# A change to a kernel

A Trainium2 kernel in Tile. Each change is traced through the code before it is run; then its result is given, and at the end why.

## The inputs

From the reference program:

~~~python
D_MODEL = 1024
BATCH = 1
SEQ = 256
DEPTH = 2
GRID_W = 64
CTX_LEN = 256
CHUNK = 128
GM_HEADS = 4
GM_HD = 64
GM_W = GM_HEADS * GM_HD
ATT_HEADS = 8
KV_HEADS = 2
HEAD_DIM = 64
Q_PER_KV = ATT_HEADS // KV_HEADS
ATT_W = ATT_HEADS * HEAD_DIM
KV_W = KV_HEADS * HEAD_DIM
WINDOW = 128
ROPE_BASE = 10000.0
SSM_HEADS = 4
SSM_HD = 64
SSM_W = SSM_HEADS * SSM_HD
SSM_GROUPS = 2
SSM_STATE = 128
BC_W = SSM_GROUPS * SSM_STATE
CONV_K = 5
XBC_W = SSM_W + 2 * BC_W
MIX_W = GM_W + ATT_W + SSM_W
IN_SIZES = (GM_W, GM_W, ATT_W, KV_W, KV_W, SSM_W, XBC_W, 2 * SSM_HEADS)
IN_W = 2 * GM_W + ATT_W + 2 * KV_W + SSM_W + XBC_W + 2 * SSM_HEADS
D_FF = 2816
N_EXPERTS = 8
TOP_K = 2
N_DENSE = (DEPTH + 1) // 2
N_MOE = DEPTH // 2
EPS = 1e-6
kernel_name = "hybrid_parallel_mixer_dit_trunk"
~~~

The reference program's inputs, by name, type and shape:

~~~text
x: float32 [1, 256, 1024]
c: float32 [1, 1024]
ctx: float32 [1, 256, 1024]
c_ctx: float32 [1024]
w_mod: float32 [2, 1024, 6144]
b_mod: float32 [2, 6144]
norm1_g: float32 [2, 1024]
norm2_g: float32 [2, 1024]
w_in: float32 [2, 1024, 2312]
w_out: float32 [2, 1024, 1024]
gm_v_g: float32 [2, 256]
gm_ws: float32 [2, 4, 128, 128]
gm_bs: float32 [2, 4, 128]
att_q_g: float32 [2, 64]
att_k_g: float32 [2, 64]
att_sink: float32 [2, 8]
ssm_conv_w: float32 [2, 5, 768]
ssm_conv_b: float32 [2, 768]
ssm_dt_bias: float32 [2, 2, 4]
ssm_a_log: float32 [2, 2, 4]
ssm_d: float32 [2, 4]
ssm_norm_g: float32 [2, 256]
ffn_w_gate: float32 [1, 1024, 2816]
ffn_w_up: float32 [1, 1024, 2816]
ffn_w_down: float32 [1, 2816, 1024]
moe_router: float32 [1, 1024, 8]
moe_w_gate: float32 [1, 8, 1024, 2816]
moe_w_up: float32 [1, 8, 1024, 2816]
moe_w_down: float32 [1, 8, 2816, 1024]
~~~

## The kernel

This version passes the check below. Parts that the changes do not touch are left out, as marked.

~~~python
import contextlib
from contextlib import ExitStack
import numpy as np
import concourse.bass as bass
import concourse.tile as tile
from concourse import mybir
F32 = mybir.dt.float32
F32R = mybir.dt.float32r
I32 = mybir.dt.int32
U32 = mybir.dt.uint32
AF = mybir.ActivationFunctionType
ALU = mybir.AluOpType
AX = mybir.AxisListType.X
PSUM = bass.MemoryType.PSUM
P = 128
D = 1024
KB = D // P
# ... lines 18 to 24 left out
NCH = NFB // 2
EPS = 1e-6
NEG = -1e30
CONV_K = 5
# ... lines 29 to 37 left out
PARAMS = {}
NPARAM = 0
for _n, _w in (("b_mod", 2 * 48), ("g1", 2 * KB), ("g2", 2 * KB), ("conv_w", 2 * 6 * CONV_K), ("conv_b", 2 * 6),
               ("qg", 2), ("kg", 2), ("ssm_d", 2 * 2), ("ssm_g", 2 * 2), ("dt_bias", 2 * 8), ("a_log", 2 * 8),
               ("sink", 2 * 8)):
    PARAMS[_n] = (NPARAM, _w)
    NPARAM += _w
# ... lines 45 to 72 left out
    row, col = (t // 64).astype(f32), (t % 64).astype(f32)
# ... lines 74 to 83 left out
def pack(inp):
# ... lines 85 to 98 left out
    par = np.zeros((P, NPARAM), f32)
# ... lines 100 to 111 left out
    for n, src in (("dt_bias", "ssm_dt_bias"), ("a_log", "ssm_a_log"), ("sink", "att_sink")):
        put(n, np.broadcast_to(a[src].reshape(1, 16), (P, 16)))
    o["params"] = par
# ... lines 115 to 134 left out
    gu = mo[:, :, 0:2].reshape(NE, NCH, 2, P, 4, 2, 256)
    for j, n in enumerate(("moe_w_gate", "moe_w_up")):
        gu[:, :, :, :, :, j] = a[n][0].reshape(NE, 2, 4, P, NCH, 256).transpose(0, 4, 1, 3, 2, 5)
    mo[:, :, 2] = a["moe_w_down"][0].reshape(NE, NCH, 2, P, D).transpose(0, 1, 3, 2, 4).reshape(NE, NCH, P, 2048)
    assert np.shares_memory(gu, mo)
    o["moe"] = mo
    return o
class Order:
# ... lines 143 to 160 left out
    def wait(self, cond):
        self.poll()
        for _ in range(200000):
# ... lines 164 to 169 left out
    def fg(self, gen):
        for _ in gen:
# ... lines 172 to 177 left out
class Weights:
    def __init__(self, net, items, nraw, nhi):
# ... lines 180 to 184 left out
        self.raw, self.hl, self.at = {}, {}, {}
        self.land, self.ready = {}, {}
        self.queue = self.splits = 0.0
    def _load(self):
        i = self.i_load
        _, src, width, _ = self.items[i]
        net = self.net
        if isinstance(src, tuple):
            _, p, c, j = src
            src = net.d["moe"][0, c, j] if p == NE - 1 else net.d["moe"][bass.ds(net.expert(p), 1), c, j].rearrange("e p f -> p (e f)")
        pool, bufs = self.ring[self.at_ring]
        self.at_ring = (self.at_ring + 1) % len(self.ring)
        t = pool.tile([P, WW if pool is net.wp else 2048], F32, tag="raw", name="wraw", bufs=bufs)
        net.nc.sync.dma_start(t[:, :width], src)
        self.raw[i] = t
        self.at[i] = net.o.clk
# ... lines 201 to 207 left out
    def _split(self, halves=2):
        i = self.i_split
        _, _, width, split = self.items[i]
# ... lines 211 to 216 left out
        if not self.half:
            n = self.nsplit % self.nhi
            self.nsplit += 1
            pool, bufs = (net.wp, 2) if n < 2 else (net.mp, self.nhi - 2)
# ... lines 221 to 227 left out
        for h in range(self.half, min(n, self.half + halves)):
            cs = slice(width // n * h, width // n * (h + 1))
            nc.scalar.activation(hi[:, cs], t[:, cs], AF.Copy)
            nc.vector.tensor_tensor(lo[:, cs], t[:, cs], hi[:, cs].bitcast(F32), op=ALU.subtract)
# ... lines 232 to 241 left out
    def _due(self, i, need):
# ... lines 243 to 245 left out
        if not net.routed:
            return net.o.clk - self.at[i] > net.LAG
        return net.o.clk > self.land[i] and net.o.clk > self.splits - net.SPLIT / 2
    def advance(self, need=-1):
        while True:
            moved = False
            while self.i_load < len(self.items) and self.i_load - min(self.raw, default=self.i_load) < self.nraw and \
                    (self.net.routed or self.items[self.i_load][0][0] not in ("gu", "dn") or self.items[self.i_load][0][1] == NE - 1):
# ... lines 254 to 274 left out
    def done(self, n=1):
        for _ in range(n):
# ... lines 277 to 285 left out
class Net:
# ... lines 287 to 291 left out
    def dump(self, name, ap, src=slice(None)):
        if name in self.dbg:
            self.nc.sync.dma_start(self.dbg[name][:, src] if src != slice(None) else self.dbg[name], ap)
    def G(self, shape=None, dt=F32, name="g"):
        return self.gp.tile(shape or [P, 512], dt, tag="g", name=name)
    def bulk(self, name):
        return self.pp.tile([P, 512], F32, tag="b", name=name, bufs=self.nb)
    def bank(self, name="ps"):
        return self.pp.tile([P, 512], F32, tag="c", name=name, bufs=self.nc_banks)
# ... lines 301 to 304 left out
    def mm(self, out, l, r, start, stop):
        n = 1
        for x in r.shape[1:]:
            n *= x
        f = 1 if (l.dtype == F32R and n >= 256) else 4
        self.o.clk += f * max(n, 64) * 0.000422 + 0.002
        self.nc.tensor.matmul(out, l, r, start=start, stop=stop)
    def tp(self, out, src, n=P):
        self.o.clk += 0.11
        ident = self.c("ident")
        self.nc.tensor.transpose(out, src, ident if n == P else ident[0:n, 0:n])
# ... lines 316 to 319 left out
    def par(self, name, a=0, b=None):
        o, w = PARAMS[name]
        return self.params[:, o + a:o + (w if b is None else b)]
    def col(self, name, i):
        o, _ = PARAMS[name]
        return self.params[:, o + i:o + i + 1]
    def rsqrt(self, ps, scale, n):
        nc = self.nc
        v, l, e = self.G(name="rs_v"), self.G(name="rs_l"), self.G(name="rs_e")
        nc.scalar.activation(v[:, :n], ps, AF.Identity, bias=self.eps, scale=scale)
        self.act_fn(l[:, :n], v[:, :n], AF.Ln)
        self.act_fn(e[:, :n], l[:, :n], AF.Exp, scale=-0.5)
# ... lines 332 to 335 left out
    def rsqrt_narrow(self, s, scale, n):
        nc = self.nc
        v, t, e = self.small([P, n], "nv"), self.small([P, n], "nl"), self.small([P, n], "ne")
        nc.vector.tensor_scalar(v, s, scale, EPS, op0=ALU.mult, op1=ALU.add)
        self.act_fn(t, v, AF.Ln)
        self.act_fn(e, t, AF.Exp, scale=-0.5)
# ... lines 342 to 360 left out
    def split(self, hi, lo, src):
        self.nc.scalar.activation(hi, src, AF.Copy)
        self.nc.vector.tensor_tensor(lo, src, hi.bitcast(F32), op=ALU.subtract)
    def mods(self, l, ns):
        ps = self.bulk("modp")
        for i, n in enumerate(ns):
# ... lines 367 to 378 left out
        rows = self.G(name="modrows")
        self.nc.scalar.activation(rows, ps, AF.Copy)
        self.o.spawn(self.mods_end(l, ns, rows), 1)
        yield
    def mods_end(self, l, ns, rows):
        nc = self.nc
        yield 0.8
        pt = self.bank("modt")
        for j in range(4):
            self.tp(pt[:, P * j:P * j + P], rows[:, P * j:P * j + P])
        m = self.modT[l]
        src = pt.rearrange("p (b g m) -> p b m g", b=4, g=4)
        for i, n in enumerate(ns):
            nc.vector.tensor_reduce(m[:, 4 * n:4 * n + 4, :], src[:, :, 2 * i:2 * i + 2, :], axis=AX, op=ALU.add)
# ... lines 393 to 396 left out
    def norm(self, l, which, xready, halves=False):
        nc = self.nc
        ps = self.pp.tile([P, 512], F32, tag="n", name="ssq", bufs=1)
# ... lines 400 to 406 left out
        last = KB - 2 if halves else KB
        for k in range(last):
# ... lines 409 to 420 left out
        sc = None
# ... lines 422 to 426 left out
        def apply(ks, s, r):
            cs = slice(256 * s, 256 * s + 256)
            for k in ks:
                u = self.G(name="nu")
                nc.vector.scalar_tensor_tensor(u[:, cs], self.xT[k][:, cs], sc[:, k, s:s + 1], r, op0=ALU.mult, op1=ALU.mult)
                sh = m[:, a + k, s:s + 1]
                hi, lo = his[k][:, cs], los[k][:, cs]
                nc.scalar.activation(hi, u[:, cs], AF.Identity, bias=sh)
                if k % 2:
                    nc.scalar.activation(u[:, cs], u[:, cs], AF.Identity, bias=sh)
                    nc.gpsimd.tensor_tensor(lo, u[:, cs], hi.bitcast(F32), op=ALU.subtract)
                else:
                    nc.vector.scalar_tensor_tensor(lo, u[:, cs], sh, hi.bitcast(F32), op0=ALU.add, op1=ALU.subtract)
        if halves:
            for s in (1, 0):
# ... lines 442 to 444 left out
                if s == 1:
# ... lines 446 to 449 left out
                    if mods_in():
                        sc = self.scales(l, which)
            if sc is None:
                yield from until(mods_in)
                sc = self.scales(l, which)
# ... lines 455 to 466 left out
        sc = self.scales(l, which)
# ... lines 468 to 472 left out
    def scales(self, l, which):
        sc = self.small([P, KB, 2], "sc")
        gain = self.par("g1" if which == 0 else "g2", KB * l, KB * l + KB)
        self.nc.vector.scalar_tensor_tensor(sc, self.modT[l][:, 24 * which + 8:24 * which + 16, :], 1.0,
                                            gain.unsqueeze(2).to_broadcast([P, KB, 2]), op0=ALU.add, op1=ALU.mult)
        return sc
# ... lines 479 to 503 left out
    def mixer_fg(self, l):
# ... lines 505 to 508 left out
        self.gvg = self.ka.tile([P, 256], F32, tag="gvg", name="gvg")
        self.gws = self.ka.tile([P, 4, P], F32, tag="gws", name="gws")
        self.gbs = self.ka.tile([P, 2, P], F32, tag="gbs", name="gbs")
        if l == 0:
            nc.sync.dma_start(self.const[:, 2 * P:], self.d["consts"][:, 2 * P:NKEEP])
            self.consta = self.ka.tile([P, NCONST - NKEEP], F32, name="consta")
# ... lines 515 to 530 left out
        for i, it in enumerate(order):
# ... lines 532 to 539 left out
    def fg_kv(self, l, act, y0):
# ... lines 541 to 543 left out
        self.nc.scalar.activation(vraw, vps, AF.Copy)
# ... lines 545 to 555 left out
    def fg_g(self, l, act, y0):
# ... lines 557 to 559 left out
        for tp in range(2):
            g = self.G(name="gv") if tp >= y0 // CTX else None
            for i in range(2):
# ... lines 563 to 566 left out
                if g is not None:
                    nc.scalar.activation(g[:, 256 * i:256 * i + 256], ps[:, :256], AF.Copy)
# ... lines 569 to 579 left out
        if all(t is not None for t in self.xbc):
# ... lines 581 to 583 left out
    def fg_u(self, l, act, y0):
        yield from self.pair(l, 0, ("gup", "gup"), act, (y0, y0))
        self.gus = self.evac("gu", y0)
        self.o.spawn(self.gmlp_s(), 2)
    def evac(self, name, y0):
        ts = []
        for j in range(2):
            t = self.G(name=name)
            self.nc.scalar.activation(t[:, y0:], self.ps[j][:, :T - y0], AF.Copy)
# ... lines 593 to 610 left out
    def outproj(self, l):
# ... lines 612 to 615 left out
        def split():
            for i in order:
# ... lines 618 to 621 left out
                self.dump(f"mix{l}_{i}", self.mix[i][:, y0:], slice(y0, T))
# ... lines 623 to 627 left out
    def outproj_fg(self, l, his, los, order, lat_only):
        o, y0 = self.o, self.y0
        o.wait(lambda: len(his) == 8)
        if lat_only:
            self.kax.close()
            self.mk = self.pools.enter_context(self.tc.tile_pool(name="mk", bufs=1, side="right", reuse_waits="tile"))
# ... lines 634 to 636 left out
        for ch in range(4):
            w = self.w.get(("wout", l, ch))
            ps = [self.bulk("op") for _ in range(2)]
# ... lines 640 to 652 left out
    def conv(self, blk, ps, c0):
# ... lines 654 to 658 left out
        nc.scalar.activation(xp[:, s0:, 2:258], ps[:, :T - c0].rearrange("p (s t) -> p s t", t=256), AF.Copy)
        acc = self.G(name="convacc")
        av = acc.rearrange("p (s t) -> p s t", t=256)[:, s0:, :]
        o = (l * 6 + blk) * CONV_K
        mid = CONV_K // 2
        nc.scalar.activation(acc[:, c0:], ps[:, :T - c0], AF.Identity, bias=self.col("conv_b", l * 6 + blk), scale=self.col("conv_w", o + mid))
        for t in (0, 1, 3, 4):
            nc.vector.scalar_tensor_tensor(av, xp[:, s0:, t:t + 256], self.col("conv_w", o + t), av, op0=ALU.mult, op1=ALU.add)
        self.xbc[blk] = acc
    def head_norm(self, ps, n, gcol):
# ... lines 669 to 674 left out
        pm = self.bank("hms")
# ... lines 676 to 680 left out
    def rope(self, dst):
        nc = self.nc
        pr = self.bank("rot")
# ... lines 684 to 698 left out
    def make_k(self, ps):
# ... lines 700 to 707 left out
        pw = self.bank("ksw")
        self.mm(pw, self.c("swap"), t, True, True)
        kd = [self.G(name=f"kd{i}") for i in range(2)]
        for kv in range(2):
            a, b = slice(64 * kv, 64 * kv + 64), slice(64 - 64 * kv, P - 64 * kv)
            nc.vector.tensor_copy(kd[kv][a, :], t[a, :])
            nc.scalar.activation(kd[kv][b, :], pw[b, :], AF.Copy)
        yield 2.0
        self.k = kd
    def make_v(self, vraw):
        yield 1.0
        pv = self.bank("vt")
# ... lines 720 to 722 left out
        self.nc.scalar.activation(vtok, pv, AF.Copy)
        yield 1.0
        self.v = vtok
    def attention(self, b):
# ... lines 727 to 731 left out
        hs = slice(8 * l + 2 * b, 8 * l + 2 * b + 2)
        def scores(s, qb):
# ... lines 734 to 737 left out
            for h in range(2):
                ps = self.pp.tile([P, 512], F32, tag="n", name="S", bufs=1) if h == self.SN else self.bank("S")
# ... lines 740 to 750 left out
            for h in range(2):
                p = self.G(name="prob")
                self.act_fn(p[:, :nk], S[h][:, :nk], AF.Exp, bias=nm[:, h:h + 1], scale=0.125, accum_out=sm[:, h:h + 1])
# ... lines 754 to 761 left out
        def turned(s, qb, pr, PT):
            nk = 256 if s == 0 else 512
            for h in range(2):
                pt = self.bank("PTp")
                for j in range(nk // P):
                    self.tp(pt[:, P * j:P * j + P], pr[h][:, P * j:P * j + P])
                for j in range(nk // 256):
                    src = pt[:, 256 * j:256 * j + 256].rearrange("p (j q) -> p j q", q=P)
                    nc.scalar.activation(PT[h][j][:, :, qb, :], src, AF.Copy)
        def values(s, PT):
            po = self.bank("pv")
# ... lines 773 to 777 left out
            nc.scalar.activation(out[:, 256 * s:256 * s + 256], po[:, :256], AF.Copy)
        units = [(s, qb) for s in range(y0 // CTX, 2) for qb in range(2)]
        pend, PT = [], None
        for i in range(len(units) + self.AD[l]):
# ... lines 782 to 784 left out
            if i >= self.AD[l]:
                (s, qb), pr = pend.pop(0)
                if qb == 0:
                    PT = [[self.G([P, 2, 2, P], name="PT") for _ in range(s + 1)] for h in range(2)]
# ... lines 789 to 794 left out
    def gmlp_v(self, act, w, t, ps):
        whi, wlo = w
        his, los = act
        ts = slice(P * t, P * t + P)
        for k in range(KB):
            ws = slice(GD * k, GD * k + GD)
# ... lines 801 to 816 left out
    def gmlp_s(self):
# ... lines 818 to 829 left out
        for b in range(2):
            gu = gus[b]
            ps = self.bank("gs")
# ... lines 833 to 840 left out
            nc.gpsimd.tensor_tensor(o[:, y0:], o[:, y0:], gu[:, y0:], op=ALU.mult)
            self.mix[b] = o
            yield 1.0
    def ssd_dt(self, dtp):
# ... lines 845 to 849 left out
        self.act_fn(z, z, AF.Exp, scale=-1.0)
# ... lines 851 to 866 left out
        ps = self.bank("acp")
# ... lines 868 to 882 left out
    def ssd(self):
# ... lines 884 to 889 left out
        for lst, src in ((xt, 0), (bt, 2)):
            for pair in range(2):
                pt = self.bank("tok")
                for t in range(2):
                    for j in range(2):
                        tb = 2 * pair + t
                        self.tp(pt[:, 256 * t + P * j:256 * t + P * j + P], xbc[src + j][:, P * tb:P * tb + P])
                g = self.G(name="tokm")
                (nc.vector.tensor_copy(g, pt) if src else nc.scalar.activation(g, pt, AF.Copy))
# ... lines 899 to 901 left out
        def scaled(src, coef, tb, d, name):
            o = self.ka.tile([P, 256], F32, tag=name, name=name, bufs=3)
            nc.gpsimd.tensor_tensor(o.rearrange("p (h e) -> p h e", e=64), tok(src, tb).rearrange("p (h e) -> p h e", e=64),
# ... lines 905 to 908 left out
        for i in range(4):
# ... lines 910 to 916 left out
            for d in range(2):
                tb = tbs[d]
                ps = self.bank("st")
                for g in range(2):
                    self.mm(ps[:, P * g:P * g + P], tok(bt, tb)[:, P * g:P * g + P], xw[d][:, P * g:P * g + P], True, True)
                S = self.ka.tile([P, 256], F32, tag="S", name="S", bufs=7)
# ... lines 923 to 929 left out
        ysb = [self.G(name="ysb") for _ in range(2)]
        for tb in range(y0 // P, TB):
            ts = slice(P * tb, P * tb + P)
            yield 0.1
            pg = self.bank("Gp")
# ... lines 935 to 937 left out
            for d in range(2):
                tri = self.c("tri_b" if d else "tri_f")
                pa = self.bank("acB")
                for h in range(4):
                    self.mm(pa[:, P * h:P * h + P], da[:, tb, 4 * d + h:4 * d + h + 1].to_broadcast([P, P]), tri, True, True)
                gm = self.ka.tile([P, 2, P], F32, tag="gmask", name="gmask", bufs=2)
# ... lines 944 to 963 left out
            py = self.bank("y")
            for b in range(2):
                for i, (a, m) in enumerate(terms):
                    for h in (2 * b, 2 * b + 1):
                        self.mm(py[64 * (h % 2):64 * (h % 2) + 64, P * b:P * b + P], a[:, 64 * h:64 * h + 64], m[:, P * h:P * h + P],
                                i == 0, i == len(terms) - 1)
            for b in range(2):
                nc.vector.scalar_tensor_tensor(ysb[b][:, ts], xbc[b][:, ts], self.col("ssm_d", 2 * l + b), py[:, P * b:P * b + P],
# ... lines 972 to 974 left out
    def ssd_gate(self):
# ... lines 976 to 986 left out
        ps = self.bank("gss")
# ... lines 988 to 995 left out
    def ffn_up(self, fs, act, mids, cuts=((0, T),)):
# ... lines 997 to 1000 left out
        for a, b in cuts:
            last = b == cuts[-1][1]
            groups = [[i] for i in range(len(fs))] if last else [list(range(len(fs)))]
            for grp in groups:
                yield from self.project([(ps[i][j][:, a:b], ws[i], lambda t, k, j=j: t[:, D * j + P * k:D * j + P * k + P], a, b - a)
                                         for i in grp for j in range(2)], act)
                if last:
# ... lines 1008 to 1016 left out
    def ffn_down(self, l, g, mids, nf):
        his, los = [m[0] for m in mids[:nf]], [m[1] for m in mids[:nf]]
        del mids[:nf]
        for ch in range(4):
            w = self.w.get(("fdn", g, ch))
            ps = [self.bulk("fd") for _ in range(2)]
# ... lines 1023 to 1047 left out
    def plan(self):
# ... lines 1049 to 1080 left out
        for g, fs in enumerate((range(9), range(9, 17), range(17, 22))):
# ... lines 1082 to 1092 left out
        for kind, p, c in self.steps():
            for i in (range(2) if kind == "gu" else (2,)):
                key = (kind, p, c, i) if kind == "gu" else (kind, p, c)
                it.append((key, ("moe", p, c, i), 2048, self.wide(p) + (p == 0)))
        return it
    def phase_a(self):
        o = self.o
        o.fg(self.mods(0, [0, 1, 2, 3]))
        for l in range(2):
# ... lines 1102 to 1104 left out
            if self.stop == f"mix{l}":
                o.drain()
                for i in range(8):
                    self.dump(f"xm{l}_{i}", self.xT[i])
# ... lines 1109 to 1116 left out
            for g, (fs, nf) in enumerate(((range(9), 8), (range(9, 17), 8), (range(17, 22), 6))):
# ... lines 1118 to 1136 left out
    def latent_norm(self, l, xready):
        nc = self.nc
        ps = self.pp.tile([P, 512], F32, tag="n", name="ssq", bufs=1)
        yield from until(lambda: all((l, j) in self.mods_done for j in range(6, 10)))
        sc, shift = self.scales(l, 1), self.modT[l][:, 24:32, :]
        self.hs = [(sc[:, k, 1:2], shift[:, k, 1:2]) for k in range(KB)]
        rt = [self.bank("rt") for _ in range(2)]
# ... lines 1144 to 1147 left out
        nc.vector.tensor_tensor(self.wr, self.wr, sc[:, :, 1:2].to_broadcast([P, KB, NE]), op=ALU.mult)
# ... lines 1149 to 1166 left out
        for t in range(2):
            nc.scalar.activation(self.hr[t], self.acc[:, t, :], AF.Copy, scale=rc[:, t:t + 1])
        self.logits = L
    def route(self):
# ... lines 1171 to 1191 left out
        for i, o in enumerate((o1, o2)):
# ... lines 1193 to 1198 left out
        pc = self.bank("pos")
        both = self.mask.rearrange("p t e -> p (t e)")
# ... lines 1201 to 1224 left out
        def places(src, name):
            d = self.once([P, 2, NE + 1], name, F32)
            h = self.once([P, 2, NE, NE], "plh")
            for t in range(2):
                nc.vector.tensor_tensor(h[:, t], src[:, t, :].unsqueeze(1).to_broadcast(sq), eq, op=ALU.mult)
# ... lines 1230 to 1233 left out
        self.gate = places(self.gatee, "gate")
        nc.vector.tensor_copy(self.gate[:, :, NE:NE + 1], self.gate[:, :, 0:1])
# ... lines 1236 to 1250 left out
    def prelude(self, l):
        nc = self.nc
        self.accset = False
        self.mod5row = self.mk.tile([P, D], F32, name="mod5row")
        self.acc = self.mk.tile([P, 2, D], F32, name="acc")
        for q in range(2):
            yield from until(lambda: (l, 10 + q) in self.mods_done)
            pt = self.bank("m5")
            for j in range(4):
                self.mm(pt[:, P * j:P * j + P], self.modT[l][:, 40 + 4 * q + j, 1:2].to_broadcast([P, P]), self.c("ident"), True, True)
            nc.scalar.activation(self.mod5row[:, 512 * q:512 * q + 512], pt, AF.Copy)
        for q in range(2):
            yield from until(lambda: all((4 * q + j, 1) in self.xready for j in range(4)))
            yield 1.5
            for t in range(2):
                pt = self.bank("xT")
                for j in range(4):
                    self.tp(pt[:, P * j:P * j + P], self.xT[4 * q + j][:, CTX + P * t:CTX + P * t + P])
                nc.scalar.activation(self.acc[:, t, 512 * q:512 * q + 512], pt, AF.Copy)
        self.accset = True
    def expert(self, p):
        if p not in self.ex_reg:
            self.ex_reg[p] = self.nc.values_load(self.regs[:, p:p + 1], engines=[mybir.EngineType.SP], min_val=0, max_val=NE - 1)
        return self.ex_reg[p]
    def gather(self, g):
        nc = self.nc
        places = self.GROUPS[g]
        m = len(places)
        wide = self.wide(places[0])
        assert len({self.slots(p) for p in places}) == 1
        ns = self.slots(places[0])
        oh = [self.mp.tile([P, 192], F32, tag="oh", name="oh", bufs=2) for _ in range(2)]
        for i, p in enumerate(places):
            for t in range(2):
                nc.vector.tensor_scalar(oh[t][:, ns * i:ns * i + ns], self.c("iota", 0, ns),
                                        self.pos0[:, t, 0:1] if p == NE - 1 else self.pos[:, t, p:p + 1], None, op0=ALU.is_equal)
        yield 1.5
        if wide:
            x = self.mp.tile([P, 2, KB, P], F32R, tag="xw", name="xw", bufs=2)
        else:
            x = self.mp.tile([P, m, KB, self.slots(places[0])], F32, name=f"xs{g}", bufs=1)
        n = m * self.slots(places[0])
        nk = min(KB, 512 // n if n != 192 else 2)
        for k in range(0, KB, nk):
            ps = self.bank("xe")
            for j in range(nk):
                for t in range(2):
                    self.mm(ps[:, n * j:n * j + n], self.hr[t][:, P * (k + j):P * (k + j) + P], oh[t][:, :n], t == 0, t == 1)
            src = ps[:, :n * nk].rearrange("p (j i s) -> p i j s", j=nk, i=m)
            h = self.mp.tile([P, nk, P], F32, tag="xsum", name="h", bufs=self.YB) if wide else None
            for j in range(nk):
                sc, sh = self.hs[k + j]
                nc.scalar.activation(h[:, j, :] if wide else x[:, :, k + j, :], src[:, 0, j, :] if wide else src[:, :, j, :], AF.Identity,
                                     scale=sc, bias=sh)
            if wide:
                self.split(x[:, 0, k:k + nk, :], x[:, 1, k:k + nk, :], h)
            yield 1.0
        for i, p in enumerate(places):
            self.xe[p] = (x[:, 0], x[:, 1]) if wide else x[:, i]
    def onehot(self, p):
        nc = self.nc
        yield from until(lambda: len(self.ohT) < 3)
        self.ohT[p] = None
        oh = self.mp.tile([P, 2, P], F32, tag="oh1", name="oh1", bufs=1)
        n = self.slots(p)
        for t in range(2):
            nc.vector.tensor_scalar(oh[:, t, :].rearrange("p (a b) -> p a b", b=n), self.c("iota", 0, n).unsqueeze(1).to_broadcast([P, P // n, n]),
                                    self.pos0[:, t, 0:1] if p == NE - 1 else self.pos[:, t, p:p + 1], None, op0=ALU.is_equal)
        yield 1.5
        pt = self.bank("ohT")
        for t in range(2):
            self.tp(pt[:, P * t:P * t + P], oh[:, t, :])
        ohT = self.mp.tile([P, 2, P], F32R, tag="ohT", name="ohT", bufs=3)
        nc.scalar.activation(ohT.rearrange("p a b -> p (a b)"), pt[:, :256], AF.Copy)
        yield 1.0
        self.ohT[p] = ohT
    SU = 4.0
    YB = 1
    NRAW, MKRAW = 4, 5
    MPRAW, HL_B, LAG, NS = 3, 2, 6.0, 2
    PIECE, LANDS, SPLIT = 2.45, 4.8, 1.15
# ... lines 1332 to 1338 stand in the diff
        out = []
        for p, counts in self.RUNS:
            n = NCH if p is not None else max(counts)
            for i in range(n):
                ns = [q.pop(0) for q, m in zip(small, counts) for _ in range(m * (i + 1) // n - m * i // n)]
                out.append(((p, i) if p is not None else None, ns))
        assert not any(small)
        return out
    def steps(self):
        pw, pn, out = None, [], []
        for w, ns in self.rounds() + [(None, [])]:
            out += [("gu", *w)] if w else []
            out += [("dn", *pw)] if pw else []
            for m in (32, 64):
                out += [("gu", *x) for x in ns if self.slots(x[0]) == m] + [("dn", *x) for x in pn if self.slots(x[0]) == m]
            pw, pn = w, ns
        return out
    def slots(self, p):
        return 32 if p == NE else min(self.CAPS[p], P)
    def wide(self, p):
        return self.slots(p) == P
    def tiled(self, ps, x, w, ws, a, z):
        m = x.shape[-1]
        n = (ws.stop - ws.start) * m // P
        for g in range(P // m):
            self.mm(ps[m * g:m * g + m, :n], x, w[:, ws.start + n * g:ws.start + n * g + n], a, z)
            if g:
                self.o.clk -= 4 * n * 0.000422
    def tiled_up(self, ps, x, w, k):
        for g in range(2):
            r = 64 * (k % 2) + 32 * g
            ws = 512 * (k % 4) + 256 * g
            self.mm(ps[r:r + 32, :256], x[:, k, :], w[:, ws:ws + 256], k < 2, k >= KB - 2)
# ... lines 1372 to 1378 stand in the diff
        for j in range(2):
            self.tp(pt[:, at + P * j:at + P * j + P], v[:, P * j:P * j + P])
    def turned(self, pt, at, m):
# ... lines 1382 to 1388 stand in the diff
        else:
            src = src.rearrange("p (j g s) -> p j g s", j=2, g=2)
        s = self.mp.tile([P, 2, m], F32, tag=f"silx{m}", name="silx", bufs=5 if m == 32 else 4)
        self.act_fn(s, src[:, :, 0, :], AF.Silu)
        self.nc.vector.tensor_tensor(s, s, src[:, :, 1, :], op=ALU.mult)
        return s
    def experts(self):
        nc, o = self.nc, self.o
        self.xe, self.ohT, self.py = {}, {}, {}
# ... lines 1398 to 1403 stand in the diff
            for x in ([w] if w else []) + ns:
                o.wait(lambda: x[0] in self.xe)
                if x in self.AHEAD:
                    o.spawn(self.gather(self.AHEAD[x]), 2)
            held, late = [], 0
            if w:
                p, c = w
                x = self.xe[p]
                if p == 0:
                    o.wait(lambda: NE in self.xe)
                ps = self.pp.tile([P, 512], F32, tag="gu", name="gu", bufs=2)
                for i in range(2):
                    t = self.w.get(("gu", p, c, i))
                    for kk in range(4):
                        k = 4 * i + kk
                        for j, (u, v) in enumerate(((x[0], t[0]), (x[1], t[0]), (x[0], t[1]))):
                            self.mm(ps, u[:, k, :], v[:, 512 * kk:512 * kk + 512], k == 0 and j == 0, k == KB - 1 and j == 2)
                    if p == 0:
                        held.append(t[2])
                        late += 1
                        self.w.hi_done()
                    else:
                        self.w.done()
                    yield
                sil = self.mp.tile([P, 256], F32, tag="sil", name="sil", bufs=1)
                self.act_fn(sil, ps[:, :256], AF.Silu)
                nc.vector.tensor_tensor(sil, sil, ps[:, 256:], op=ALU.mult)
            if pw:
                t = self.down(*pw[:4])
                if late or pw[0] == 0:
                    late += 1
                    self.w.hi_done()
                else:
                    self.w.done()
                yield
            sx = None
            if held:
                px = self.pp.tile([P, 512], F32, tag="gu", name="gux", bufs=2)
                for k in range(KB):
                    self.tiled_up(px, self.xe[NE], held[k // 4], k)
                sx = self.narrow_mid(px, 32)
                yield
            if pw and pw[0] == 0:
                self.down_rest(t[2], pw[1], pw[4])
                yield
            if late:
                self.w.done(late)
            mids = []
            for m in (32, 64):
                for p, c in ns:
                    if self.slots(p) != m:
                        continue
                    x = self.xe[p]
                    ps = self.pp.tile([P, 512], F32, tag="gu", name="gu", bufs=2)
                    for i in range(2):
                        t = self.w.get(("gu", p, c, i))
                        for k in range(4 * i, 4 * i + 4):
                            if m == 32:
                                self.tiled_up(ps, x, t, k)
                            else:
                                self.tiled(ps, x[:, k, :], t, slice(512 * (k % 4), 512 * (k % 4) + 512), k == 0, k == KB - 1)
                        self.w.done()
                        yield
                    mids.append((p, c, m, self.narrow_mid(ps, m)))
                for p, c, mx in pn:
                    if self.slots(p) == m:
                        self.down_small(p, c, mx)
                        yield
            pn = []
            if sx is not None:
                mids.insert(0, (NE, w[1], 32, sx))
            jobs = [[x, x[3]] for x in mids] + ([[None, sil]] if w else [])
            for i, x in enumerate(jobs):
                if i % 2 == 0:
                    pt = self.bank("mT" if i + 1 == len(jobs) else "mTx")
                self.turn(pt, 256 * (i % 2), x[1])
                x[1] = pt
            pw = None
            if w:
                at = 256 * ((len(jobs) - 1) % 2)
                mh = self.mp.tile([P, 256], F32R, tag="mh", name="mh", bufs=1)
                ml = self.mp.tile([P, 256], F32R, tag="ml", name="ml", bufs=1)
                self.split(mh, ml, jobs[-1][1][:, at:at + 256])
                pw = [*w, mh, ml, None]
            for i, (x, pt) in enumerate(jobs):
                if x is None:
                    continue
                p, c, m, _ = x
                mx = self.turned(pt, 256 * (i % 2), m)
                if p == NE:
                    pw[4] = mx
                else:
                    pn.append((p, c, mx))
            yield
    def down(self, p, c, mh, ml):
        a, z = c == 0, c == NCH - 1
        if a:
            self.py[p] = [self.pp.tile([P, 512], F32, tag="py", name="py", bufs=2) for _ in range(2)]
        w = self.w.get(("dn", p, c))
        for j in range(2):
            js = slice(P * j, P * j + P)
            for i, (u, v) in enumerate(((mh, w[0]), (ml, w[0]), (mh, w[1]))):
                for n in range(2):
                    ws = slice(D * j + 512 * n, D * j + 512 * n + 512)
                    self.mm(self.py[p][n], u[:, js], v[:, ws], a and j == 0 and i == 0, z and j == 1 and i == 2)
        if c == NCH - 2 and p:
            self.o.spawn(self.onehot(p), 1)
        if z and p:
            self.finished(p)
        return w
    def down_rest(self, w, c, mx):
        nc = self.nc
        ps = self.bank("pyx")
        for j in range(2):
            self.tiled(ps, mx[:, j, :], w, slice(D * j, D * j + D), j == 0, j == 1)
        if c == 0:
            self.py[NE] = self.mp.tile([P, 256], F32, name="rest", bufs=1)
            nc.vector.tensor_copy(self.py[NE], ps[:, :256])
        else:
            nc.vector.tensor_tensor(self.py[NE], self.py[NE], ps[:, :256], op=ALU.add)
        if c == NCH - 2:
            self.o.spawn(self.onehot(0), 1)
            self.o.spawn(self.onehot(NE), 1)
        if c == NCH - 1:
            self.finished(0)
    def down_small(self, p, c, mx):
        if c == 0:
            self.py[p] = self.pp.tile([P, 512], F32, tag="pys" if self.slots(p) == 64 else "pyx", name="pys", bufs=1)
        w = self.w.get(("dn", p, c))
        for j in range(2):
            self.tiled(self.py[p], mx[:, j, :], w, slice(D * j, D * j + D), c == 0 and j == 0, c == NCH - 1 and j == 1)
        self.w.done()
        if c == NCH - 2:
            self.o.spawn(self.onehot(p), 1)
        if c == NCH - 1:
# ... lines 1539 to 1545 stand in the diff
            ys = [(f[:, 1024 * n:1024 * n + 512], f[:, 1024 * n + 512:1024 * n + 1024]) for n in range(2)]
        else:
            ys = [tuple(self.mp.tile([P, 512], F32R, tag=nm, name=nm, bufs=1) for nm in ("yh", "yl"))]
        for n, (yh, yl) in enumerate(ys):
            y = self.mp.tile([P, 512], F32, tag="xsum", name="y", bufs=self.YB)
# ... lines 1551 to 1559 stand in the diff
        yield from self.finish(p, self.begin(p))
        if p == 0:
            yield from until(lambda: not self.finishing[False])
            yield from self.finish(NE, self.begin(NE))
    def begin(self, p):
        self.finishing[self.wide(p)] = True
        return self.halves(p)
    def finished(self, p):
        self.o.wait(lambda: not self.finishing[self.wide(p)])
        self.o.spawn(self.finishes(p), 1)
        self.o.poll()
    def finish(self, p, ys):
        nc = self.nc
        m = self.slots(p)
        parts = P // m
        w = 512 if m > 32 else 256
        wide = m == P
        yield max(3.0, self.w.splits - self.o.clk + 3.0)
        yield from until(lambda: self.ohT.get(p) is not None)
# ... lines 1579 to 1584 stand in the diff
            for t in range(2):
                pz = self.bank("sc")
                for i, v in enumerate(ys[g if wide else 0]):
# ... lines 1588 to 1595 stand in the diff
        self.finishing[wide] = False
    def overflow(self):
        nc, tc = self.nc, self.tc
        rv = nc.values_load(self.regs[:, 2 * NE:2 * NE + 1], min_val=0, max_val=LAT)
        with tc.If(rv > 0):
            with tc.For_i(0, NE, 1) as e:
                more = nc.values_load(self.regs[:, bass.ds(e + NE, 1)], min_val=0, max_val=LAT)
                with tc.If(more > 0):
                    self.overflow_of(bass.ds(e, 1))
            rest = nc.values_load(self.regs[:, 2 * NE + 1:2 * NE + 2], min_val=0, max_val=LAT)
            with tc.If(rest > 0):
                self.overflow_of(slice(0, 1), P)
            for t in range(2):
                nc.sync.dma_start(self.out[P * t:P * t + P, :], self.acc[:, t, :])
    def overflow_of(self, e, past=0):
        nc, hr = self.nc, self.hr
        pe = self.small([P, 2], "ope")
        ge = self.small([P, 2], "oge")
        for t in range(2):
            if past:
                nc.vector.tensor_scalar(pe[:, t:t + 1], self.pos2[:, t, e], -float(past), None, op0=ALU.add)
            else:
                nc.vector.tensor_copy(pe[:, t:t + 1], self.pos2[:, t, e])
            nc.vector.tensor_copy(ge[:, t:t + 1], self.gatee[:, t, e])
        oh = self.mp.tile([P, 2, P], F32, tag="ooh", name="ooh", bufs=1)
        for t in range(2):
            nc.vector.tensor_scalar(oh[:, t, :], self.c("iota"), pe[:, t:t + 1], None, op0=ALU.is_equal)
        pt = self.bank("oohT")
        for t in range(2):
            nc.tensor.transpose(pt[:, P * t:P * t + P], oh[:, t, :], self.c("ident"))
        ohT = self.mp.tile([P, 2, P], F32, tag="oohT", name="oohT", bufs=1)
        nc.vector.tensor_copy(ohT.rearrange("p a b -> p (a b)"), pt[:, :256])
        xe = self.mp.tile([P, KB, P], F32, tag="oxe", name="oxe", bufs=1)
        for q in range(2):
            ps = self.bank("oxp")
            for j in range(4):
                k = 4 * q + j
                for t in range(2):
                    self.mm(ps[:, P * j:P * j + P], hr[t][:, P * k:P * k + P], oh[:, t, :], t == 0, t == 1)
            for j in range(4):
                sc, sh = self.hs[4 * q + j]
                nc.scalar.activation(xe[:, 4 * q + j, :], ps[:, P * j:P * j + P], AF.Identity, scale=sc, bias=sh)
        py = [self.pp.tile([P, 512], F32, tag="py", name="py", bufs=2) for _ in range(2)]
        for c in range(NCH):
            w = []
            for i in range(3):
                t_ = self.wp.tile([P, WW], F32, tag="raw", name="wraw", bufs=self.nraw)
                nc.sync.dma_start(t_[:, 0:2048], self.d["moe"][e, c, i].rearrange("e p f -> p (e f)"))
                w.append(t_)
            ps = self.bank("ogu")
            for k in range(KB):
                self.mm(ps, xe[:, k, :], w[k // 4][:, 512 * (k % 4):512 * (k % 4) + 512], k == 0, k == KB - 1)
            s = self.mp.tile([P, 256], F32, tag="sil", name="sil", bufs=3)
            self.act_fn(s, ps[:, :256], AF.Silu)
            nc.vector.tensor_tensor(s, s, ps[:, 256:], op=ALU.mult)
            pt2 = self.bank("omT")
            for j in range(2):
                nc.tensor.transpose(pt2[:, P * j:P * j + P], s[:, P * j:P * j + P], self.c("ident"))
            m = self.mp.tile([P, 256], F32, tag="om", name="om", bufs=1)
            nc.scalar.activation(m, pt2[:, :256], AF.Copy)
            for j in range(2):
                for n in range(2):
                    self.mm(py[n], m[:, P * j:P * j + P], w[2][:, D * j + 512 * n:D * j + 512 * n + 512],
                            c == 0 and j == 0, c == NCH - 1 and j == 1)
        y = self.mp.tile([P, D], F32, tag="y", name="y", bufs=1)
        for n in range(2):
            cs = slice(512 * n, 512 * n + 512)
            nc.vector.tensor_tensor(y[:, cs], py[n], self.mod5row[:, cs], op=ALU.mult)
        for t in range(2):
            for n in range(2):
                cs = slice(512 * n, 512 * n + 512)
                pz = self.bank("osc")
                self.mm(pz, ohT[:, t, :], y[:, cs], True, True)
                nc.vector.scalar_tensor_tensor(self.acc[:, t, cs], pz, ge[:, t:t + 1], self.acc[:, t, cs],
                                               op0=ALU.mult, op1=ALU.add)
    ng = 33
    MSA, MSB = "", "pa"
    def ordered(self, engines):
        E = mybir.EngineType
        m = dict(p=E.PE, d=E.DVE, a=E.Activation, g=E.Pool, s=E.SP)
        return self.tc.manual_schedule(engines={m[x] for x in engines}) if engines else contextlib.nullcontext()
    def run(self):
        tc, nc, d = self.tc, self.nc, self.d
        self.nraw, self.nhi = self.NRAW, 2
        self.mods_done = set()
        self.table = self.last_act = None
        self.routed = False
        self.ex_reg = {}
        self.hn = None
# ... lines 1685 to 1698 stand in the diff
                self.nsink = self.ka.tile([P, 16], F32, name="nsink")
                nc.scalar.dma_start(self.csil, d["cT"])
                self.act_fn(self.csil, self.csil, AF.Silu)
                nc.scalar.dma_start(self.params, d["params"])
                nc.scalar.dma_start(self.const[:, :2 * P], d["consts"][:, :2 * P])
                nc.vector.memset(self.eps, EPS)
                self.act_fn(self.acoef, self.par("a_log"), AF.Exp)
                nc.vector.tensor_scalar(self.acoef, self.acoef, -1.0, None, op0=ALU.mult)
                nc.vector.tensor_scalar(self.nsink, self.par("sink"), -1.0, None, op0=ALU.mult)
                self.gb = self.kax.enter_context(tc.tile_pool(name="act", bufs=2 * KB))
                self.xpp = self.kax.enter_context(tc.tile_pool(name="xp", bufs=2))
                self.xT = [self.G(name=f"xT{k}") for k in range(KB)]
                for k in range(KB):
                    nc.scalar.dma_start(self.xT[k], d["xT"][:, k, :])
                self.o.spawn(self.norm(0, 0, {(k, s) for k in range(KB) for s in range(2)}), 1)
                with self.ordered(self.MSA):
                    self.phase_a()
                self.kax.close()
                if self.stop in ("mix0", "ffn0", "mix1"):
                    return
                self.route()
            self.nc_banks = 2
            with tc.tile_pool(name="psB", bufs=2, space=PSUM, reuse_waits="tile") as self.pp, \
                    tc.tile_pool(name="mp", bufs=2, reuse_waits="tile") as self.mp:
                self.w.nhi, self.w.nsplit = self.HL_B, 2
                self.w.more(self.mp, self.MPRAW)
                with self.ordered(self.MSB):
                    self.o.fg(self.experts())
                    self.o.drain()
            with tc.tile_pool(name="psC", bufs=2, space=PSUM) as self.pp, tc.tile_pool(name="ov", bufs=1) as self.mp:
                self.overflow()
def build(tc, d, out, dbg=None, stop=None):
    Net(tc, d, out, dbg, stop).run()
def kernel(**inputs):
    import concourse.bacc as bacc
    from concourse.bass_utils import run_bass_kernel_spmd
    nc = bacc.Bacc("TRN2", target_bir_lowering=False, num_devices=1)
    arrays, aps = {}, {}
    for name, a in pack(inputs).items():
        arrays[f"in_{name}_dram"] = a
        aps[name] = nc.dram_tensor(f"in_{name}_dram", a.shape, mybir.dt.from_np(a.dtype), kind="ExternalInput").ap()
    out = nc.dram_tensor("out_0_dram", (LAT, D), F32, kind="ExternalOutput").ap()
    with tile.TileContext(nc) as tc:
        build(tc, aps, out)
    r = run_bass_kernel_spmd(nc, [arrays], core_ids=[0])
    return r.results[0]["out_0_dram"].reshape(1, LAT, D)
~~~

## The check

Each version is built for the chip and then run in the instruction-level simulator with its race detector on. The run must end, and the outputs must be finite and agree with the reference within bounds. A version can fail by a data race, a semaphore race, a deadlock, NaN or inf, wrong values, a read of memory that it has not written, or a refusal by the build. The simulator fills memory that was never written with NaN and refuses most reads of bytes that still belong to an earlier tile. Tile gives a tile its slot at its first write; tiles of one tag take their slots in the order in which the code first writes them, while other ready work may be reordered; a deadlock over slots is found when the kernel is built.

## Change 1, to the kernel above

~~~diff
--- before.py
+++ after.py
@@ -1332,7 +1332,7 @@
     CAPS = (160, 128, 128, 64, 64, 64, 32, 32)
     GROUPS = ((7,), (1,), (3, 4, 5), (0,), (6, NE), (2,))
     AHEAD = {(7, 2): 1, (7, 3): 2, (1, 6): 3, (1, 8): 4, (0, 6): 5}
-    RUNS = ((None, (4, 0)), (1, (6, 11)), (0, (6, 11)), (2, (4, 11)), (None, (2, 0)))
+    RUNS = ((None, (4, 0)), (1, (2, 14)), (0, (10, 5)), (2, (2, 14)), (None, (4, 0)))
     SMALL = ((7, 6), (3, 4, 5))
     def rounds(self):
         small = [[(p, c) for p in ps for c in range(NCH)] for ps in self.SMALL]
@@ -1372,7 +1372,7 @@
             if g or k % 2:
                 self.o.clk -= 4 * 256 * 0.000422
     def narrow_mid(self, ps, m):
-        v = self.mp.tile([P, 256], F32, tag=f"mid{m}", name="mid", bufs=2 if m == 32 else 1)
+        v = self.mp.tile([P, 256], F32, tag=f"mid{m}", name="mid", bufs=2)
         self.nc.scalar.activation(v, ps[:, :256], AF.Copy)
         return v
     def turn(self, pt, at, v):
@@ -1382,7 +1382,7 @@
         src = pt[:, at:at + 256]
         if m == 32:
             v = src.rearrange("p (j r c) -> p j r c", j=2, r=2)
-            src = self.mp.tile([P, 2, 64], F32, tag="sum32", name="sum32", bufs=2)
+            src = self.mp.tile([P, 2, 64], F32, tag="sum32", name="sum32", bufs=1)
             self.nc.scalar.activation(src, v[:, :, 0, :], AF.Copy)
             self.nc.vector.tensor_tensor(src, src, v[:, :, 1, :], op=ALU.add)
             src = src.rearrange("p j (g s) -> p j g s", g=2)
@@ -1398,6 +1398,9 @@
         self.finishing = [False, False]
         self.ndone = 0
         self.last = self.steps()[-1][1]
+        self.mod5part = self.mp.tile([P, 256], F32, name="mod5part", bufs=1)
+        for g in range(4):
+            nc.gpsimd.tensor_copy(self.mod5part[32 * g:32 * g + 32, :], self.mod5row[32 * g:32 * g + 32, 256 * g:256 * g + 256])
         o.spawn(self.gather(0), 2)
         pw, pn = None, []
         for w, ns in self.rounds() + [(None, [])]:
@@ -1539,7 +1542,6 @@
             self.finished(p)
     def halves(self, p):
         nc, m = self.nc, self.slots(p)
-        parts = P // m
         w = 512 if m > 32 else 256
         if m == P:
             f = self.mp.tile([P, 2, KB, P], F32R, tag="xw", name="fin", bufs=2).rearrange("p a k s -> p (a k s)")
@@ -1551,9 +1553,12 @@
             if m == P:
                 nc.vector.tensor_tensor(y, self.py[p][n], self.mod5row[:, 512 * n:512 * n + 512], op=ALU.mult)
             else:
-                for g in range(parts):
-                    rows = slice(m * g, m * g + m)
-                    nc.vector.tensor_tensor(y[rows, :w], self.py[p][rows, :w], self.mod5row[rows, w * g:w * g + w], op=ALU.mult)
+                if m == 32:
+                    nc.vector.tensor_tensor(y[:, :w], self.py[p][:, :w], self.mod5part, op=ALU.mult)
+                else:
+                    for g in range(2):
+                        rows = slice(m * g, m * g + m)
+                        nc.vector.tensor_tensor(y[rows, :w], self.py[p][rows, :w], self.mod5row[rows, w * g:w * g + w], op=ALU.mult)
             self.split(yh[:, :w], yl[:, :w], y[:, :w])
         return ys
     def finishes(self, p):
@@ -1579,6 +1584,18 @@
         ohT = self.ohT[p]
         if p == self.last:
             yield from until(lambda: self.ndone == NE)
+            for t in range(2):
+                pz = [self.bank("sc") if t else self.pp.tile([P, 512], F32, tag="gu", name="sc", bufs=2) for _ in range(2)]
+                for i, v in enumerate(ys[0]):
+                    for g in range(parts):
+                        rows, at = slice(m * g, m * g + m), w * g % 512
+                        self.mm(pz[w * g // 512][:, at:at + w], ohT[rows, t, :], v[rows, :w], i == 0, i == 1)
+                for h, z in enumerate(pz):
+                    cs = slice(512 * h, 512 * h + 512)
+                    nc.vector.scalar_tensor_tensor(self.acc[:, t, cs], z, self.gate[:, t, p:p + 1], self.acc[:, t, cs],
+                                                   op0=ALU.mult, op1=ALU.add)
+                    (nc.scalar if h else nc.sync).dma_start(self.out[P * t:P * t + P, cs], self.acc[:, t, cs])
+            return
         for g in range(D // w):
             cs = slice(w * g, w * g + w)
             rows = slice(0, P) if wide else slice(m * g, m * g + m)
@@ -1588,8 +1605,6 @@
                     self.mm(pz[:, :w], ohT[rows, t, :], v[rows, :w], i == 0, i == 1)
                 nc.vector.scalar_tensor_tensor(self.acc[:, t, cs], pz[:, :w], self.gate[:, t, p:p + 1], self.acc[:, t, cs],
                                                op0=ALU.mult, op1=ALU.add)
-                if p == self.last:
-                    nc.sync.dma_start(self.out[P * t:P * t + P, cs], self.acc[:, t, cs])
                 yield 1.0
         del self.ohT[p]
         self.ndone += 1
@@ -1685,14 +1700,14 @@
         with tc.tile_pool(name="keep", bufs=1) as keep, ExitStack() as self.pools, ExitStack() as self.kax, tc.tile_pool(name="sm", bufs=2) as self.sp, \
                 tc.tile_pool(name="w", bufs=2) as self.wp:
             self.const = keep.tile([P, NKEEP], F32, name="const")
-            self.params = keep.tile([P, NPARAM], F32, name="params")
-            self.eps = keep.tile([P, 1], F32, name="eps")
             self.modT = [None, keep.tile([P, 48, 2], F32, name="modT1")]
             self.wr = keep.tile([P, KB, NE], F32, name="wr")
             self.nb, self.nc_banks = 4, 3
             self.w = Weights(self, self.plan(), self.nraw, self.nhi)
             with tc.tile_pool(name="psA", bufs=4, space=PSUM) as self.pp, tc.tile_pool(name="g", bufs=self.ng) as self.gp:
                 self.ka = self.kax.enter_context(tc.tile_pool(name="keepA", bufs=1))
+                self.params = self.ka.tile([P, NPARAM], F32, name="params")
+                self.eps = self.ka.tile([P, 1], F32, name="eps")
                 self.csil = self.ka.tile([P, KB, 38], F32, name="csil")
                 self.modT[0] = self.ka.tile([P, 48, 2], F32, name="modT0")
                 self.acoef = self.ka.tile([P, 16], F32, name="acoef")
~~~

### Trace

**Step 1. The hunks in order.**
- H1, `RUNS`: the counts of narrow chunks per run change. This feeds `rounds()`, `steps()`, `self.last`, the weight order and the tags `mid32`, `mid64`, `silx32`, `silx64`.
- H2, `narrow_mid`: tag `mid64` goes from 1 to 2 bufs; `mid32` stays at 2.
- H3, `turned`: tag `sum32` goes from 2 bufs to 1.
- H4, `experts`: new tile `mod5part` [128, 256] fp32 in `mp`, filled by four GpSimd copies from `mod5row`.
- H5, `halves`: `parts` is dropped; for m = 32 one multiply with `mod5part`; for m = 64 two row halves.
- H6, `finish`: a new branch for `p == self.last` with two PSUM tiles `pz` per t (tag `gu` for t = 0, tag `c` for t = 1), matmuls, the accumulate, output DMAs, then `return`.
- H7: the old output DMA is removed from the general loop.
- H8: `params` and `eps` move from `keep` to `ka` (pool `keepA`, closed with `kax`).

**Step 2. H1, counts.** `small` holds 2·NCH and 3·NCH chunks. The old sums are 4+6+6+4+2 = 22 and 11·3 = 33, so NCH = 11 (2816/256). The new sums are 4+2+10+2+4 = 22 and 14+5+14 = 33. `assert not any(small)` holds.

The first list is (7,0)…(7,10), (6,0)…(6,10). The final run has `counts` (4, 0) and n = 4, so it takes one chunk per round: (6,7) to (6,10). The closing `(None, [])` round emits `("dn", 6, 10)`. Hence `self.last = 6`, with `slots(6) = 32`, m = 32, `parts = 4`, `w = 256` and `wide` false.

**Step 3. H1, `AHEAD` against the new order.** Run 1 pops (7,0) to (7,3). These spawn gather 1 (place 1) and gather 2 (places 3, 4, 5) before run 2 needs them. (1,6) spawns gather 3 (place 0). (1,8) spawns gather 4 (places 6 and NE). Place 6 is first popped in run 3, after the five remaining chunks of 7. (0,6) spawns gather 5 (place 2). Each `o.wait(lambda: x[0] in self.xe)` has its producer spawned earlier.

**Step 4. H1 to H3, slots.** With 14 chunks over 11 rounds, `14*(i+1)//11 - 14*i//11` gives 1,1,1,2,1,1,1,2,1,1,2. Two `mid64` tiles are therefore live until `self.turn`, which H2's `bufs=2` covers. Two such rounds are never adjacent within a run, so `silx64` holds at most 3 of 4.

In run 3, 10 over 11 gives at most one 32-chunk plus `sx`, which is 2 `mid32` tiles in 2 slots. Jobs per round: run 2 has at most 1 + 2 + wide = 4, and run 3 has `sx` + 1 + 1 + wide = 4. That is two `pt` banks on tag `c` with `nc_banks = 2`.

`sum32` is written, added and read within one `turned` call, and its readers depend on no later `sum32`. One slot only serialises those calls. No slot cycle appears.

**Step 5. H4 and H5.** `mod5row` lives in `mk` and is written by `prelude` in two 512-column halves. `mk` is entered into `self.pools`, which is open through `experts`. Both operands are SBUF, which is legal for GpSimd. The copies start at partitions 0, 32, 64 and 96 and read columns 256g to 256g+256, at most 1024. Together they write all of `mod5part`, and none reads what another wrote.

Row block g gets `mod5row[rows, 256g:256g+256]`, the operand the old loop used. `self.py[6]` is PSUM with one PSUM input. `self.py[NE]` is SBUF and starts at partition 0, as `mod5part` does. `tiled` writes all 128 partitions by n = 1024·32/128 = 256 columns. The values match the old code. Net SBUF growth per partition is +1024 (`mid64`) − 512 (`sum32`) + 1024 (`mod5part`), less the freed `params`; the total cannot be formed.

**Step 6. H6, matmul addresses for m = 32.** `ys[0] = (yh, yl)`, so i = 0 has `start=True` and i = 1 has `start=False`. The output `ohT[rows, t, :]`ᵀ·v covers M = 128 partitions, all four quadrants.

| g | rows | tile | columns |
|---|---|---|---|
| 0 | 0:32 | `pz[0]` | 0:256 |
| 1 | 32:64 | `pz[0]` | 256:512 |
| 2 | 64:96 | `pz[1]` | 0:256 |
| 3 | 96:128 | `pz[1]` | 256:512 |

The issue order is i = 0 for g = 0,1,2,3, then i = 1 for g = 0,1,2,3. The old loop took a fresh `self.bank("sc")` per (g, t), so each bank saw a single row tile and a single group.

**Step 7. H6, do two row tiles write one bank unordered?** The operands of g = 0 start at partition 0 and those of g = 1 at partition 32. The Trainium skill, "TensorE: Matmul & The Clock Gate", states that small-K matmuls sliced at 32i land in distinct row groups and run concurrently, starting a few ns apart. In-order start and end does not remove that overlap.

The Trainium skill, "PSUM — Partial Sum Buffer", states that different row tiles may not access one bank at the same time, and that two such writes into one bank × quadrant raise the collision error at four or more columns. Here g = 0 and g = 1 are consecutive on TensorE and write 256 columns each into `pz[0]`, on all quadrants.

Their column ranges are disjoint, and Tile gives two TensorE instructions queue order only. Both read the same `ohT` and `yh`, already waited for by g = 0. No printed line puts a semaphore between them. The same holds for g = 2 and g = 3 in `pz[1]`. This is a PSUM bank conflict at the second matmul of t = 0, on every schedule.

**Step 8. H6, written-bits.** g = 0, i = 0 clears the bank's bits and sets columns 0:256. g = 1, i = 0 clears the whole bank again and sets 256:512. g = 0, i = 1 finds its bits clear and overwrites, so columns 0:256 keep only the `yl` term. g = 2 loses its `yh` term the same way. The main contribution of place 6 is lost in output columns 0:256 and 512:768 for tokens routed to it. This fault occurs at the fifth matmul.

**Step 9. H6 and H7, the rest.** Tags `gu` and `c` each have 2 slots for 2 tiles, and `ndone == NE` means the other eight finishes are complete. Four DMAs cover both t and both halves of `out`, each after its `acc` write. The `return` skips `ndone += 1` and `self.finishing[wide] = False`; no later finish waits on them because place 6 is last.

**Step 10. H8.** For `lat_only`, `outproj_fg` calls `self.kax.close()`, and `latent_norm` then calls `self.scales(l, 1)`, which reads `self.par("g2", …)` from `params`. The printed lines show a read of a `ka` tile traced after its pool closes, provided `latent_norm` starts after that close. The lines that spawn it, and the rest of `outproj_fg`, are left out, so this stays open. If real, it would come earlier than the H6 faults.

**Step 11. Forecast.** The version should fail. The row-tile conflict of step 7 is certain from the printed lines and falls at the second matmul of the last finish. The overwrite of step 8 follows three matmuls later. The late `params` read of step 10 is possible but rests on unseen lines. The first failure expected is the PSUM bank conflict in `pz[0]`.

Verdict before the run: it fails with a data race (chance of passing: 3 in 100).

### Result

The version failed with a data race.

~~~text
PsumBankConflict: PSUM bank conflict (core 0): PE WRITE(sc_12776) and the earlier PE WRITE(sc_12776) both use PSUM bank 3, partitions 0-31, and nothing orders them: the earlier instruction is PE instruction #7069 and engine PE is only synchronized with PE instructions through #7068. PSUM collision: two Tensor Engine matmuls from different row tiles (stationary operands at SBUF partitions 0 and 32, tiling mode 32x128) write the same PSUM bank quadrant (partitions 0-127 and 0-127) without ordering. The PE array runs different row tiles of one tiling mode concurrently; on trn2 this is NRT error 1004 (PSUM_COLLISION) at 4 or more fp32 columns per matmul and silently wrong sums at 1-2 columns.
Prior Instruction I-12778 :  PE Matmult wait:S[Activation_49]>=1145 out=[dt.float32@sc_12776_set:[[512, 128], [1, 256]]] in=[dt.float32r@yh_12770_set:[[512, 32], [1, 256]], dt.float32r@ohT_12768_set:[[256, 32], [1, 128]]] start_tensor_calc=True stop_tensor_calc=False tile_size=(32, 128) tile_position=(0, 0) 
Current Instruction I-12779 :  PE Matmult out=[dt.float32@sc_12776_set+256:[[512, 128], [1, 256]]] in=[dt.float32r@yh_12770_set+16384:[[512, 32], [1, 256]], dt.float32r@ohT_12768_set+8192:[[256, 32], [1, 128]]] start_tensor_calc=True stop_tensor_calc=False tile_size=(32, 128) tile_position=(32, 0) 
~~~

## Trying a fix

Steps 7 and 8 found it. I-12778 is g = 0 and I-12779 g = 1 at i = 0: row tiles (0, 0) and (32, 0) in sc_12776, bank 3. A bank per g cures both the collision and the cleared bits; a mere ordering wait would leave the latter.

~~~diff
--- before.py
+++ after.py
@@ -1586,14 +1586,16 @@
             yield from until(lambda: self.ndone == NE)
             for t in range(2):
-                pz = [self.bank("sc") if t else self.pp.tile([P, 512], F32, tag="gu", name="sc", bufs=2) for _ in range(2)]
+                pz = [self.bank("sc") if g % 2 else self.pp.tile([P, 512], F32, tag="gu", name="sc", bufs=2) for g in range(parts)]
                 for i, v in enumerate(ys[0]):
                     for g in range(parts):
-                        rows, at = slice(m * g, m * g + m), w * g % 512
-                        self.mm(pz[w * g // 512][:, at:at + w], ohT[rows, t, :], v[rows, :w], i == 0, i == 1)
-                for h, z in enumerate(pz):
-                    cs = slice(512 * h, 512 * h + 512)
-                    nc.vector.scalar_tensor_tensor(self.acc[:, t, cs], z, self.gate[:, t, p:p + 1], self.acc[:, t, cs],
+                        rows = slice(m * g, m * g + m)
+                        self.mm(pz[g][:, :w], ohT[rows, t, :], v[rows, :w], i == 0, i == 1)
+                for g, z in enumerate(pz):
+                    cs = slice(w * g, w * g + w)
+                    nc.vector.scalar_tensor_tensor(self.acc[:, t, cs], z[:, :w], self.gate[:, t, p:p + 1], self.acc[:, t, cs],
                                                    op0=ALU.mult, op1=ALU.add)
-                    (nc.scalar if h else nc.sync).dma_start(self.out[P * t:P * t + P, cs], self.acc[:, t, cs])
+                    if g % 2:
+                        os = slice(w * g - w, w * g + w)
+                        (nc.scalar if g > 1 else nc.sync).dma_start(self.out[P * t:P * t + P, os], self.acc[:, t, os])
             return
         for g in range(D // w):
~~~

Each bank now holds one row tile and one accumulation group. Four tiles per t take the two `gu` and two `c` slots, so no bank is added; t = 1 reuses them after the VectorE reads. Each DMA follows the two accumulates of its half. The remaining risk is the moved `params`, though the run reached the last finish without a complaint about its late read from step 10. Chance of passing: 88 in 100.

The patched version passed the check.

The pass bears out the cause: one bank per row tile cures the collision and the cleared written-bits together, though no run tested either alone; the patched version was not run on a chip. It gives up the separate slots of the two t: t = 1 now reuses the banks of t = 0 after their VectorE reads, and each 512-column accumulate becomes two of 256. The two output DMAs per t remain.

## Why change 1 failed

The rule is in the message and in the Trainium skill, "PSUM — Partial Sum Buffer": different row tiles of one tiling mode may not write one bank × quadrant unordered, whatever the columns. A chip is harmed too: error 1004 from four columns up, here 256. The original loop issued the same matmuls into a new `self.bank("sc")` per (g, t), so each tile saw one row tile and one accumulation group.

The trace in hindsight. Step 7 decided it, on the address table of step 6, and both hold.

Step 10 rested on left-out lines, the start of `latent_norm` relative to `self.kax.close()`. The result settles that doubt for the check: the first run reached the last finish, and the patched version passes with `params` and `eps` in `ka`. The SBUF total left unformed in step 5 fits, since the kernel was built.

Step 8's overwrite follows from the skill page, but no run showed it: the conflict came three matmuls earlier, and the patched version has one group per bank.

To carry over. When a change packs several matmul outputs into one PSUM tile, list each matmul's operand start partition and its `start` flag in issue order. Different row tiles of one tiling mode must not write one bank × quadrant unordered; separate banks, or a wait or an explicit drain between them, cure that, and a `start` must not fall inside another group still open in the same bank × quadrant.
